# A change to a kernel

A Trainium2 kernel in raw Bass. Each change is traced through the code before it is run; then its result is given, and at the end why.

## The inputs

From the reference program:

~~~python
D_MODEL = 1024
BATCH = 1
SEQ = 1024
DEPTH = 2
CTX_LEN = 256
GRID_W = 64
GMLP_HEADS = 4
GMLP_HEAD_DIM = 64
GMLP_CHUNK = 128
W_A = GMLP_HEADS * GMLP_HEAD_DIM
DIFF_HEADS = 4
DIFF_HEAD_DIM = 64
DIFF_V_DIM = 2 * DIFF_HEAD_DIM
W_B = DIFF_HEADS * DIFF_V_DIM
CONV_GROUPS = 4
CONV_GROUP_DIM = 64
CONV_WIDTH = 3
W_C = CONV_GROUPS * CONV_GROUP_DIM
D_MIX = W_A + W_B + W_C
D_IN = 3 * W_A + 4 * W_B + 4 * W_C
KV_START = 3 * W_A + W_B
KV_END = KV_START + 2 * W_B
Q_BLOCK = 128
ROPE_BASE = 10000.0
ROPE_PAIRS = DIFF_HEAD_DIM // 4
EPS = 1e-6
kernel_name = "hybrid_parallel_heads_dit_trunk"
_drawn_inputs = setup_inputs
def setup_inputs(seed: int = 0) -> dict:
    key = jax.random.key(seed)
    ks = jax.random.split(key, 24)
    f32 = jnp.float32
    nrm = lambda k, shape, s: jax.random.normal(k, shape, f32) * s
    return {
        "x": nrm(ks[0], (BATCH, SEQ, D_MODEL), 1.0),
        "c": nrm(ks[1], (BATCH, D_MODEL), 1.0),
        "ctx": nrm(ks[2], (BATCH, CTX_LEN, D_MODEL), 1.0),
        "c_ctx": nrm(ks[3], (D_MODEL,), 1.0),
        "w_mod": nrm(ks[4], (DEPTH, D_MODEL, 3 * D_MODEL), 0.5 * D_MODEL ** -0.5),
        "b_mod": nrm(ks[5], (DEPTH, 3 * D_MODEL), 0.02),
        "norm_g": 1.0 + nrm(ks[6], (DEPTH, D_MODEL), 0.02),
        "w_in": nrm(ks[7], (DEPTH, D_MODEL, D_IN), D_MODEL ** -0.5),
        "w_out": nrm(ks[8], (DEPTH, D_MIX, D_MODEL), D_MIX ** -0.5),
        "sgu_norm_g": 1.0 + nrm(ks[9], (DEPTH, W_A), 0.02),
        "sgu_w": nrm(ks[10], (DEPTH, GMLP_HEADS, GMLP_CHUNK, GMLP_CHUNK), GMLP_CHUNK ** -0.5),
        "sgu_b": 1.0 + nrm(ks[11], (DEPTH, GMLP_HEADS, GMLP_CHUNK), 0.02),
        "lambda_q1": nrm(ks[12], (DEPTH, DIFF_HEAD_DIM), 0.1),
        "lambda_k1": nrm(ks[13], (DEPTH, DIFF_HEAD_DIM), 0.1),
        "lambda_q2": nrm(ks[14], (DEPTH, DIFF_HEAD_DIM), 0.1),
        "lambda_k2": nrm(ks[15], (DEPTH, DIFF_HEAD_DIM), 0.1),
        "subln_g": 1.0 + nrm(ks[16], (DEPTH, DIFF_V_DIM), 0.02),
        "conv_w": nrm(ks[17], (DEPTH, CONV_WIDTH, W_C), CONV_WIDTH ** -0.5),
        "conv_b": nrm(ks[18], (DEPTH, W_C), 0.02),
        "final_g": 1.0 + nrm(ks[19], (D_MODEL,), 0.02),
    }
def setup_inputs(seed=0):
    import zlib
    import numpy as np
    out = dict(_drawn_inputs(seed))
    spreads = {}
    factors = {'ctx': 2.97,
     'norm_g': 6.203,
     'sgu_norm_g': 64.0,
     'sgu_b': 64.0,
     'lambda_q1': 7.455,
     'lambda_k1': 5.764,
     'lambda_q2': 6.372,
     'lambda_k2': 8.0,
     'subln_g': 64.0,
     'conv_b': 63.278,
     'final_g': 8.046}
    for name, (base, spread) in spreads.items():
        noise = np.random.default_rng([zlib.crc32(name.encode()), seed]).standard_normal(out[name].shape)
        drawn = base * np.exp(spread * noise) if base else spread * noise
        out[name] = __import__('jax').numpy.asarray(drawn.astype(out[name].dtype))
    for name, factor in factors.items():
        out[name] = (out[name] * factor).astype(out[name].dtype)
    return out
~~~

## The kernel

This version passes the check below. Parts that the changes do not touch are left out, as marked.

~~~python
import math
from contextlib import ExitStack
import numpy as np
import concourse.bass as bass
from concourse import mybir
F32 = mybir.dt.float32
F32R = mybir.dt.float32r
ACT = mybir.ActivationFunctionType
ALU = mybir.AluOpType
AX = mybir.AxisListType
P = 128
D = 1024
KT = D // P
DEPTH = 2
CTX_TILES = 2
LAT_TILES = 8
TILES = CTX_TILES + LAT_TILES
ROWS = TILES * P
# ... lines 19 to 22 left out
EPS = 1e-6
GW = 512
COL_U, COL_AZ, COL_Q, COL_K, COL_V, COL_BZ, COL_CB, COL_CX = 0, 512, 768, 1280, 1792, 2304, 2816, 3328
GROUPS = [(COL_U, 512), (COL_AZ, 256), (COL_CB, 512), (COL_CX, 512), (COL_BZ, 512),
# ... lines 27 to 32 stand in the diff
def q_tiles(l):
    return list(range(TILES)) if l < DEPTH - 1 else list(range(CTX_TILES, TILES))
def row_chunks(l):
    c = [(0, 256, 0, 256), (256, 512, 1, 0), (768, 512, 2, 0)]
    return c if l < DEPTH - 1 else c[1:]
def lam_init(l):
# ... lines 39 to 44 stand in the diff
def key_turns(t):
# ... lines 46 to 51 stand in the diff
def prep_turns(l):
    return [(i, m, r0, r1) for i, turns in enumerate((q_turns(l), K_TURNS)) for m in range(2) for r0, r1 in turns]
def slot_plan(l):
    what = []
    for t in range(1, len(q_tiles(l)) + 1):
        if chunk_due(l, t - 2):
            what.append("values")
        what += ["turn"] * len(key_turns(q_tiles(l)[t - 1]))
    what.append("values")
    banks = [6 + n % 2 for n in range(len(what))]
# ... lines 62 to 65 left out
    for n, b in enumerate(banks):
        back = next(d for d in range(1, total + 1) if banks[(n - d) % total] == b)
        plan.append((what[n], b, back))
    return plan
def build(nc, x, c, ctx_in, c_ctx, w_mod, b_mod, norm_g, w_in, w_out, sgu_g, sgu_w, sgu_b,
          lq1, lk1, lq2, lk2, subln_g, conv_w, conv_b, final_g, cos_t, sin_t, out,
          x1_d, yT_d, bz_d, gate_d):
    with ExitStack() as st:
        def sb(name, shape, dt=F32):
# ... lines 75 to 84 stand in the diff
        ident = sb("ident", [P, P])
        ones = sb("ones", [P, P])
        cosT = sb("cosT", [P, LAT_TILES, HD])
        sinT = sb("sinT", [P, LAT_TILES, HD])
        vc = sb("vc", [P, DEPTH, V_ROWS])
        condT = sb("condT", [P, 2, KT])
        shA = sb("shA", [P, DEPTH, 2, 2, KT])
        stat = sb("stat", [P, 3, TILES])
# ... lines 93 to 96 left out
        Z = sb("Z", [P, 2, 2])
        rz = sb("rz", [P, 4, 2])
        ez = sb("ez", [P, TILES])
        PS = st.enter_context(nc.psum_tensor("PS", [P, 8, 512], F32))
        PF = PS[:, :, :].rearrange("p b n -> p (b n)")
        Hs = H[:, :].rearrange("p (s k n) -> p s k n", s=2, k=KT)
        X = QX[:, 0:TILES * D].rearrange("p (r d) -> p r d", d=D)
        XT = TILES * D
        uv = QX[:, 0:5120].rearrange("p (r n) -> p r n", n=512)
        az = QX[:, 5120:7680].rearrange("p (r n) -> p r n", n=256)
# ... lines 107 to 112 stand in the diff
        wraw = RAW[:, 0:KT * GW].rearrange("p (k n) -> p k n", k=KT)
        sguG = SM[:, 2048:2304]
        kst = H[:, 0:5120].rearrange("p (s m n) -> p s m n", s=2, m=2)
# ... lines 116 to 118 left out
        prob = RAW[:, :].rearrange("p (b m n) -> p b m n", b=2, m=2)
        rope = RAW[:, :].rearrange("p (b r n) -> p b r n", b=2, n=2 * P)
        def head_cols(h, off):
            return slice(off, off + P) if h is None else bass.ds(h * P + off, P)
        def swapped(h, i):
            if i == 0 and h is not None:
                return qkv[:, CTX_TILES:TILES, bass.ds(h * P + GW, P)]
            return SM[:, ROWS * i:ROWS * i + LAT_TILES * P].rearrange("p (r n) -> p r n", n=P)
# ... lines 127 to 135 stand in the diff
            "n_sq", "n_ms", "n_root", "n_rstd", "n_xn", "n_turned", "n_hi", "n_h", "sg_ms",
            "sg_root", "sg_rstd", "sg_in", "sgw_turned", "sgw_ready", "sg_full", "sg_free",
            "ya_ready", "cc_cx", "yc_ready", "yc_out", "bz_ready", "bz_out", "rope_mul",
            "rope_swap", "rope_ready", "ctx_qk", "v_hi", "v_lo", "gate_in", "y_hi", "y_lo", "n_lo"]
        own = [
# ... lines 141 to 143 left out
            "y_out", "bzh_in", "o_full", "o_z",
# ... lines 145 to 147 left out
        common = {n: sem(n) for n in shared + once}
        common["x_in"] = [sem(f"x_in{i}") for i in range(3)]
        common["y_in"] = [sem(f"y_in{i}") for i in range(4)]
        S = [{**common, **{n: sem(f"L{l}_{n}") for n in own}} for l in range(DEPTH)]
# ... lines 152 to 164 left out
        def _(sp):
            for l in range(DEPTH):
# ... lines 167 to 173 left out
                for i, a in enumerate((lq1, lk1, lq2, lk2)):
                    sp.dma_start(SM[:, 256 * l + HD * i:256 * l + HD * (i + 1)],
                                 a[l].partition_broadcast(P)).then_inc(vec_in, 16)
# ... lines 177 to 207 stand in the diff
            for l in range(DEPTH):
# ... lines 209 to 221 stand in the diff
                load_group(l, G_AZ)
# ... lines 223 to 228 stand in the diff
                for a in range(2):
                    sp.dma_start(yT_d[a, :, lo_row:ROWS].rearrange("p (r n) -> p r n", n=P),
                                 uv[:, ts[0]:TILES, 256 + P * a:256 + P * (a + 1)]).then_inc(s["y_out"], 16)
                load_group(l, G_Q)
                for i in range(2):
                    sp.wait_ge(s["yc_ready"], i + 1 + 2 * l)
                    sp.dma_start(yT_d[6 + i, :, lo_row:ROWS], SM[:, lo_row:ROWS]).then_inc(s["yc_out"], 16)
# ... lines 236 to 240 left out
                load_group(l, G_O0)
                with sp.Fori(0, HEADS) as h:
                    sp.wait_ge(s["v_lo"], h + (1 + 4 * l))
                    sp.dma_start(qkv[:, ts[0]:TILES, bass.ds(h * P + 2 * GW, P)],
                                 bz_d[bass.ds(h, 1), :, lo_row:ROWS].rearrange("o p (r n) -> p (o r) n", n=P)).then_inc(s["bzh_in"], 16)
                    sp.wait_ge(s["yb_ready"], h + 1)
                    sp.dma_start(yT_d[bass.ds(h + 2, 1), :, lo_row:ROWS].rearrange("o p (r n) -> p (o r) n", n=P),
                                 qkv[:, ts[0]:TILES, bass.ds(h * P, P)]).then_inc(s["y_out"], 16)
# ... lines 249 to 256 stand in the diff
                    o = XT + ROWS * (i % 4)
                    sp.dma_start(QX[:, o + lo_row:o + ROWS], yT_d[i, :, lo_row:ROWS]).then_inc(s["y_in"][i % 4], 16)
                if l == 0:
                    x0 = S[l]["x_in"][0]
                    sp.dma_start(X[:, 0:2, :], ctx_in[0].rearrange("(r p) d -> p r d", p=P)).then_inc(x0, 16)
                    sp.dma_start(X[:, 2:10, :], x[0].rearrange("(r p) d -> p r d", p=P)).then_inc(x0, 16)
                else:
                    sp.wait_ge(S[0]["x_out"], 16 * TILES)
                    sp.dma_start(X[:, 2:10, :], x1_d[2:10].rearrange("r p d -> p r d")).then_inc(s["x_in"][0], 16)
                load_group(l, G_O1)
                if l == 0:
                    load_group(l + 1, G_UV)
                    for n, r in enumerate(ts):
                        sp.wait_ge(s["o_x"], nq + n + 1)
                        sp.dma_start(x1_d[r], X[:, r, :]).then_inc(s["x_out"], 16)
                else:
                    sp.wait_ge(s["y_lo"], KT + 8 * l)
                    sp.dma_start(QX[:, XT + 1024:XT + 2048], final_g.partition_broadcast(P)).then_inc(s["fg_in"], 16)
                    for n, r in enumerate(ts):
                        sp.wait_ge(s["f_y"], n + 1)
                        sp.dma_start(out[0, P * n:P * (n + 1), :], X[:, r, :]).then_inc(s["f_out"], 16)
                    sp.wait_ge(s["f_out"], 16 * nq)
        @block.gpsimd
        def _(pool):
# ... lines 281 to 286 left out
            for l in range(DEPTH):
# ... lines 288 to 302 left out
                with pool.Fori(0, HEADS) as h:
                    full = 0
                    for n in range(nq):
                        if n + n0 >= CTX_TILES:
# ... lines 307 to 309 left out
                            nc.gpsimd.tensor_tensor(e1, e1, rz[:, 3, b:b + 1].to_broadcast([P, ROWS - P * LOW_KEYS]), ALU.mult).then_inc(s["comb_mul"], 1)
                            pool.wait_ge(s["comb_mul"], h * LAT_TILES + (full + 1))
                            nc.gpsimd.tensor_tensor(e0, e0, e1, ALU.add).then_inc(s["comb"], 1)
                            full += 1
                        if n == 0:
                            pool.wait_ge(s["v_hi"], h + (1 + 4 * l))
                            nc.gpsimd.tensor_tensor(vhl[:, 1, :, :], qkv[:, :, bass.ds(h * P + 2 * GW, P)],
                                                    vhl[:, 0, :, :].bitcast(F32), ALU.subtract).then_inc(s["v_lo"], 1)
# ... lines 318 to 324 left out
                    nc.gpsimd.tensor_tensor(y, y, SM[:, P * n0:ROWS].rearrange("p (r n) -> p r n", n=P), ALU.mult).then_inc(s["yb_ready"], 1)
        @block.tensor
        def _(pe):
            mm = nc.tensor.matmul
            pe.wait_ge(ident_ready, 3)
            pe.wait_ge(vec_in, 16 * 22)
            for l in range(DEPTH):
# ... lines 332 to 359 stand in the diff
                return mm(o, wt(1), mv(0), start=False, stop=stop)
            def rows_unit(bank, r, w, wait_n, last_of_group):
                for k in range(KT):
                    if wait_n is not None:
                        pe.wait_ge(w_lo, wait_n + k + 1)
                    t = three(PS[:, bank, 0:w], lambda i: Hs[:, i, k, P * r:P * (r + 1)],
# ... lines 366 to 369 left out
            def cols_unit(bank, ct, l, wait_n, last_of_group):
                for k in range(KT):
                    if wait_n is not None:
                        pe.wait_ge(w_lo, wait_n + k + 1)
                    for r0, n, b, o in row_chunks(l):
                        t = three(PS[:, bank + b, o:o + n], lambda i: W[:, i, k, P * ct:P * (ct + 1)],
                                  lambda i: Hs[:, i, k, r0:r0 + n], k == 0, k == KT - 1)
                    if last_of_group and k < KT - 1:
                        t.then_inc(w_used, 1)
                return t
            for l in range(DEPTH):
# ... lines 381 to 408 stand in the diff
                        u = ub[g] + ct
                        if u >= ub[G_CBC] + 2:
                            pe.wait_ge(s["p_free"], u - 1)
# ... lines 412 to 483 left out
                with pe.Fori(0, HEADS) as h:
# ... lines 485 to 517 left out
                    for t in range(1, nq + 1):
# ... lines 519 to 528 left out
                        for run in runs[2:]:
                            pe.wait_ge(s["comb"], h * LAT_TILES + (ts[t - 1] - CTX_TILES + 1))
# ... lines 531 to 540 left out
                for g in range(2):
                    for n, r in enumerate(ts):
                        u = nq * g + n
                        if u >= 5:
                            pe.wait_ge(s["o_z"], u - 4)
                        t = rows_unit(u % 5, r, GW, KT * (NG * l + G_O0 + g) if n == 0 else None, n == nq - 1)
                        t.then_inc(s["o_full"], 1)
        @block.scalar
        def _(act):
            A = nc.scalar.activation
            act.wait_ge(setup_turned, 1)
            A(condT[:, :, :], PS[:, 0, 128:144].rearrange("p (j k) -> p j k", j=2), ACT.Silu).then_inc(cond_ready, 1)
# ... lines 553 to 565 stand in the diff
                act.wait_ge(w_raw, 16 * (n + 1))
                for k in range(KT):
                    if n and k < KT - 1:
                        act.wait_ge(w_used, (KT - 1) * (n - 1) + k + 1)
# ... lines 570 to 598 stand in the diff
                    act.wait_ge(s["p_full"], n + 1)
                    A(uv[:, r, :], PS[:, n % 5, :], ACT.Gelu_apprx_tanh).then_inc(s["p_free"], 1)
                    act.wait_ge(s["p_free"], n + 1)
                    if n:
                        act.wait_ge(s["sg_sq"], n)
                    A(QX[:, 7680:7936], uv[:, r, 256:512], ACT.Square, accum_out=stat[:, 2, r:r + 1]).then_inc(s["sg_sq"], 1)
                act.wait_ge(s["sg_ms"], 1 + 1 * l)
                A(stat[:, 0, ts[0]:], stat[:, 0, ts[0]:], ACT.Sqrt).then_inc(s["sg_root"], 1)
                for n, r in enumerate(ts):
# ... lines 608 to 611 left out
                    A(az[:, r, :], PS[:, u % 5, 0:256], ACT.Silu).then_inc(s["p_free"], 1)
                for g in (G_CBC, G_CXZ, G_BZ):
                    for ct in range(4):
# ... lines 615 to 619 left out
                        if g == G_CBC:
                            A(cbc[:, ct, lo:], src, ACT.Copy).then_inc(s["p_free"], 1)
# ... lines 622 to 689 left out
                with act.Fori(0, HEADS) as h:
                    n = nprep
                    def exps(q, m):
                        w = 256 if ts[q] < CTX_TILES else ROWS
                        act.wait_ge(s[f"max{m}"], h * nq + (q + 1))
                        A(prob[:, q % 2, m, 0:w], PF[:, 1536 * m:1536 * m + w], ACT.Exp,
                          bias=nmax[:, m, q % 2:q % 2 + 1], accum_out=Z[:, m, q % 2:q % 2 + 1]).then_inc(s[f"exp{m}"], 1)
                    def turned_hi(q, k0, k1, n):
                        c0 = (ts[q] - chunk_of(ts[q])[0]) * P
# ... lines 699 to 742 left out
                else:
                    for n, r in enumerate(ts):
                        act.wait_ge(s["o_x"], nq + n + 1)
                        if n:
                            act.wait_ge(s["f_sq"], n)
                        A(QX[:, XT + 2048:XT + 3072], X[:, r, :], ACT.Square, accum_out=stat[:, 0, r:r + 1]).then_inc(s["f_sq"], 1)
                        act.wait_ge(s["f_ms"], n + 1)
                        A(stat[:, 1, r:r + 1], stat[:, 1, r:r + 1], ACT.Sqrt).then_inc(s["f_root"], 1)
        @block.vector
        def _(dve):
            V = nc.vector
            dve.wait_ge(vec_in, 16 * 22)
            for l in range(DEPTH):
                lv = SM[:, 256 * l:256 * (l + 1)].rearrange("p (a b n) -> p a b n", a=2, b=2)
                o = SM[:, 512 + P * l:512 + P * (l + 1)].rearrange("p (a n) -> p a n", a=2)
                V.tensor_tensor(o, lv[:, :, 0, :], lv[:, :, 1, :], ALU.mult).then_inc(lam_dve, 1)
                dve.wait_ge(lam_dve, 2 * l + 1)
                V.reduce_sum(lamE[:, l, 0:2], o, AX.X).then_inc(lam_dve, 1)
            for l in range(DEPTH):
                dve.wait_ge(lam_exp, l + 1)
                V.scalar_tensor_tensor(out=nlam[:, l:l + 1], in0=lamE[:, l, 3:4], scalar=lam_init(l), in1=lamE[:, l, 2:3],
                                       op0=ALU.subtract, op1=ALU.subtract).then_inc(lam_dve, 1)
            dve.wait_ge(setup_turned, 1)
            dve.wait_ge(cond_ready, 1)
            V.tensor_copy(vc[:, :, :], PS[:, 0, 0:128].rearrange("p (l v) -> p l v", l=2)[:, :, 0:V_ROWS]).then_inc(setup_cols, 1)
# ... lines 768 to 774 stand in the diff
                                    vc[:, l, 8 * part:8 * part + 8].unsqueeze(1).to_broadcast([P, 2, KT]), ALU.add).then_inc(mod_cols, 1)
                dve.wait_ge(mod_cols, 3 * l + 2)
# ... lines 777 to 826 stand in the diff
                dve.wait_ge(s["sg_root"], 1 + 1 * l)
                V.reciprocal(stat[:, 0, ts[0]:], stat[:, 0, ts[0]:]).then_inc(s["sg_rstd"], 1)
                dve.wait_ge(s["sg_rstd"], 1 + 1 * l)
                dve.wait_ge(s["sg_in"], 32 + 32 * l)
                for r in ts:
                    V.scalar_tensor_tensor(out=uv[:, r, 256:512], in0=uv[:, r, 256:512], scalar=stat[:, 0, r:r + 1],
                                           in1=sguG[:, :], op0=ALU.mult, op1=ALU.mult).then_inc(s["sg_v"], 1)
                split_lo(l, G_CBC)
                half = nq // 2
                for hh in range(4):
                    for i in range(2):
# ... lines 838 to 840 left out
                        V.scalar_tensor_tensor(out=u, in0=PS[:, 6 + i, 0:half * HD].rearrange("p (r n) -> p r n", n=HD),
                                               scalar=vc[:, l, V_SB + hh:V_SB + hh + 1], in1=u, op0=ALU.add, op1=ALU.mult).then_inc(s["sg_free"], 1)
                dve.wait_ge(s["sg_free"], 8 + 8 * l)
                dve.wait_ge(s["p_free"], ub[G_CBC])
                V.tensor_tensor(uv[:, ts[0]:, 0:256], uv[:, ts[0]:, 0:256], az[:, ts[0]:, :], ALU.mult).then_inc(s["ya_ready"], 1)
                split_lo(l, G_CXZ)
                for i in range(2):
                    dve.wait_ge(s["p_free"], ub[G_CXZ] + i + 1)
# ... lines 849 to 854 stand in the diff
                    dve.wait_ge(s["cc_cx"], i + 1 + 2 * l)
                    if i:
                        dve.wait_ge(s["yc_out"], 16 * i + 32 * l)
                    V.tensor_scalar(acc[:, lo:], t[:, lo:], tap[1], vc[:, l, V_CB + i:V_CB + i + 1], ALU.mult, ALU.add).then_inc(s["conv"], 1)
                    nconv += 1
                    for a, b in ([(0, 256), (256, ROWS)] if l == 0 else [(256, ROWS)]):
                        for j, (oa, ob, ia, ib) in enumerate(((a + 1, b, a, b - 1), (a, b - 1, a + 1, b))):
                            dve.wait_ge(s["conv"], nconv)
                            V.scalar_tensor_tensor(out=acc[:, oa:ob], in0=t[:, ia:ib], scalar=tap[2 * j], in1=acc[:, oa:ob],
                                                   op0=ALU.mult, op1=ALU.add).then_inc(s["conv"], 1)
                            nconv += 1
                    dve.wait_ge(s["conv"], nconv)
                    V.tensor_tensor(acc[:, lo:], acc[:, lo:], cbc[:, i, lo:], ALU.mult).then_inc(s["conv"], 1)
# ... lines 868 to 870 left out
                    V.tensor_tensor(acc[:, lo:], acc[:, lo:], cxz[:, i, lo:], ALU.mult).then_inc(s["yc_ready"], 1)
# ... lines 872 to 911 left out
                with dve.Fori(0, HEADS) as h:
# ... lines 913 to 934 left out
                    def turned_lo(q, k0, k1, n):
                        c0 = (ts[q] - chunk_of(ts[q])[0]) * P
# ... lines 937 to 986 left out
                for g in range(2):
                    for n, r in enumerate(ts):
# ... lines 989 to 998 left out
                        V.tensor_tensor(z, PS[:, u % 5, :], SM[:, D * j + GW * g:D * j + GW * (g + 1)], ALU.mult).then_inc(s["o_z"], 1)
                        dve.wait_ge(s["o_z"], u + 1)
                        xs = X[:, r, GW * g:GW * (g + 1)]
                        V.tensor_tensor(xs, xs, z, ALU.add).then_inc(s["o_x"], 1)
                        if g == 1 and l == DEPTH - 1:
# ... lines 1004 to 1009 left out
                            V.scalar_tensor_tensor(out=X[:, r, :], in0=X[:, r, :], scalar=stat[:, 1, r:r + 1],
                                                   in1=QX[:, XT + 1024:XT + 2048], op0=ALU.mult, op1=ALU.mult).then_inc(s["f_y"], 1)
# ... lines 1012 to 1025 left out
def kernel(**inputs):
# ... lines 1027 to 1029 left out
    arrays, args = {}, []
    cos, sin = rope_tables()
    for name, a in [(n, np.ascontiguousarray(inputs[n])) for n in _INS] + [("cos_t", cos), ("sin_t", sin)]:
        arrays[f"in_{name}"] = a
# ... lines 1034 to 1040 stand in the diff
    return r.results[0]["out_0"]
~~~

## The check

Each version is built for the chip and then run in the instruction-level simulator with its race detector on. The run must end, and the outputs must be finite and agree with the reference within bounds. A version can fail by a data race, a semaphore race, a deadlock, NaN or inf, wrong values, a read of memory that it has not written, or a refusal by the build. The simulator fills memory that was never written with NaN and refuses most reads of bytes that still belong to an earlier tile.

## Change 1, to the kernel above

~~~diff
--- before.py
+++ after.py
@@ -27,6 +27,7 @@
           (COL_Q, 512), (COL_K, 512), (COL_V, 512), (0, 512), (512, 512)]
 G_UV, G_AZ, G_CBC, G_CXZ, G_BZ, G_Q, G_K, G_V, G_O0, G_O1 = range(10)
 NG = len(GROUPS)
+NORM_BANKS = [(0, 7), (5, 6, 7)]
 NORM_CHUNKS = [(0, 2), (2, 6), (6, 10)]
 SC = 1.0 / math.sqrt(HD)
 V_BSH, V_BSC, V_G, V_SUB, V_CW, V_CB, V_SB, V_ROWS = 0, 8, 16, 24, 25, 31, 33, 37
@@ -39,6 +40,8 @@
     return 0.8 - 0.6 * math.exp(-0.3 * l)
 def q_turns(l):
     return [(0, 4), (4, 8), (8, 10)] if l < DEPTH - 1 else [(2, 6), (6, 10)]
+WM_COLS, WM_SLOTS = 1024, 8
+WM_TILES = KT * 3 * D // WM_COLS
 K_TURNS = [(0, 4), (4, 8), (8, 10)]
 LOW_KEYS = 6
 PREP_BANKS = (0, 1, 2, 6, 7)
@@ -46,6 +49,10 @@
     return [(0, 2)] if t < CTX_TILES else [(0, 4), (4, LOW_KEYS), (LOW_KEYS, TILES)]
 def chunk_of(t):
     return (0, 2) if t < 2 else ((2, 6) if t < 6 else (6, 10))
+def norm_order(l):
+    return NORM_CHUNKS if l == 0 else NORM_CHUNKS[1:] + NORM_CHUNKS[:1]
+def n_xn_due(l, i):
+    return sum(b - a for a, b in norm_order(l)[:i + 1])
 def chunk_due(l, n):
     t = q_tiles(l)[n] if n >= 0 else None
     return chunk_of(t) if t is not None and chunk_of(t)[1] == t + 1 else None
@@ -75,10 +82,10 @@
             return st.enter_context(nc.sbuf_tensor(name, shape, dt))
         def sem(name):
             return st.enter_context(nc.semaphore(name))
-        with nc.sbuf_tensor("WM", [P, 15360], F32) as WM:
-            pass
         H = sb("H", [P, 2 * KT * ROWS], F32R)
         QX = sb("QX", [P, TILES * 3 * GW])
+        with nc.sbuf_tensor("WM", [P, WM_SLOTS, WM_COLS], F32) as WM:
+            pass
         W = sb("W", [P, 2, KT, GW], F32R)
         RAW = sb("RAW", [P, 4 * ROWS])
         SM = sb("SM", [P, ROWS + LAT_TILES * P])
@@ -107,6 +114,8 @@
         cbc = QX[:, 7680:12800].rearrange("p (c n) -> p c n", c=4)
         cxz = QX[:, 12800:15360].rearrange("p (c n) -> p c n", c=2)
         ws_in = QX[:, 12800:13312].rearrange("p (h n) -> p h n", h=4)
+        mod_row = QX[0:2, XT + 3072:XT + 5120]
+        gate_row = [SM[0:2, D * (1 - l):D * (2 - l)] for l in range(DEPTH)]
         wsT = QX[:, 13312:13824].rearrange("p (h n) -> p h n", h=4)
         bzs = QX[:, 0:5120].rearrange("p (c n) -> p c n", c=4)
         qkv = QX[:, :].rearrange("p (r n) -> p r n", n=3 * GW)
@@ -127,9 +136,9 @@
         vec_in, tab_in = sem("vec_in"), sem("tab_in")
         ident_ready, setup_turned, setup_cols = sem("ident_ready"), sem("setup_turned"), sem("setup_cols")
         cond_ready, lam_dve, lam_exp = sem("cond_ready"), sem("lam_dve"), sem("lam_exp")
-        wm_in = [sem(f"wm_in{b}") for b in range(5)]
+        wm_in = [sem(f"wm_in{b}") for b in range(WM_SLOTS)]
         wm_used, mod_sums, mod_rows = sem("wm_used"), sem("mod_sums"), sem("mod_rows")
-        mod_turned, mod_cols, gate_sums = sem("mod_turned"), sem("mod_cols"), sem("gate_sums")
+        mod_turned, mod_cols = sem("mod_turned"), sem("mod_cols")
         gate_rows, gate_out, bgate_in = sem("gate_rows"), sem("gate_out"), sem("bgate_in")
         w_raw, w_hi, w_lo, w_used = sem("w_raw"), sem("w_hi"), sem("w_lo"), sem("w_used")
         shared = [
@@ -177,31 +186,35 @@
             sp.dma_start(RAW[0:8, 512:640], c[0].rearrange("(n p) -> n p", p=P)).then_inc(vec_in, 16)
             sp.dma_start(RAW[8:16, 512:640], c_ctx.rearrange("(n p) -> n p", p=P)).then_inc(vec_in, 16)
             def load_gate_bias(l):
-                sp.dma_start(RAW[:, 3 * D:4 * D], b_mod[l, 2 * D:3 * D].partition_broadcast(P)).then_inc(bgate_in, 16)
-            def store_gates(l):
-                for j in range(2):
-                    sp.wait_ge(gate_rows, 4 * l + 2 * j + 2)
-                    sp.dma_start(gate_d[l, j], RAW[:, 4 * D:5 * D]).then_inc(gate_out, 16)
-            for j in range(DEPTH * KT):
-                if j >= 5:
-                    sp.wait_ge(wm_used, j - 4)
-                sp.dma_start(WM[:, 3 * D * (j % 5):3 * D * (j % 5 + 1)],
-                             w_mod[j // KT, P * (j % KT):P * (j % KT + 1), :]).then_inc(wm_in[j % 5], 16)
-                if j == 4:
+                sp.dma_start(gate_row[l], b_mod[l, 2 * D:3 * D].partition_broadcast(2)).then_inc(bgate_in, 16)
+            load_gate_bias(0)
+            xv = x[0].rearrange("(r p) d -> p r d", p=P)
+            for j in range(DEPTH * WM_TILES):
+                k, c0 = j % WM_TILES // 3, WM_COLS * (j % 3)
+                if j >= WM_SLOTS:
+                    sp.wait_ge(wm_used, j - WM_SLOTS + 1)
+                sp.dma_start(WM[:, j % WM_SLOTS, :],
+                             w_mod[j // WM_TILES, P * k:P * (k + 1), c0:c0 + WM_COLS]).then_inc(wm_in[j % WM_SLOTS], 16)
+                if j == 8:
+                    sp.dma_start(X[:, 0:2, :], ctx_in[0].rearrange("(r p) d -> p r d", p=P)).then_inc(S[0]["x_in"][0], 16)
+                if j == 11:
+                    sp.dma_start(X[:, 2:6, :], xv[:, 0:4, :]).then_inc(S[0]["x_in"][1], 16)
+                if j == 15:
+                    sp.dma_start(X[:, 6:10, :], xv[:, 4:8, :]).then_inc(S[0]["x_in"][2], 16)
+                if j == 20:
+                    sp.wait_ge(lam_dve, 2 * DEPTH)
+                    load_gate_bias(1)
+                if j == WM_TILES + 4:
                     sp.wait_ge(setup_turned, 1)
-                    load_gate_bias(0)
+                    sp.dma_start(wraw[:, :, 0:GW], w_in[0, :, 0:GW].rearrange("(k p) n -> p k n", p=P)).then_inc(w_raw, 16)
+                if j == WM_TILES + 12:
                     sp.dma_start(cosT[:, :, :], cos_t).then_inc(tab_in, 16)
                     sp.dma_start(sinT[:, :, :], sin_t).then_inc(tab_in, 16)
-                if j == KT + 4:
-                    store_gates(0)
-                    load_gate_bias(1)
-            store_gates(1)
+                    sp.wait_ge(gate_rows, 2)
+                    sp.dma_start(gate_d[0], gate_row[0]).then_inc(gate_out, 16)
             def load_group(l, g):
                 n = NG * l + g
-                if n:
-                    sp.wait_ge(w_lo, KT * n)
-                else:
-                    sp.wait_ge(gate_out, 16 * 2 * DEPTH)
+                sp.wait_ge(w_lo, KT * n)
                 col, w = GROUPS[g]
                 src = (w_out if g >= G_O0 else w_in)[l, :, col:col + w]
                 sp.dma_start(wraw[:, :, 0:w], src.rearrange("(k p) n -> p k n", p=P)).then_inc(w_raw, 16)
@@ -209,13 +222,6 @@
                 s = S[l]
                 ts = q_tiles(l)
                 nq, lo_row = len(ts), ts[0] * P
-                if l == 0:
-                    load_group(l, G_UV)
-                    sp.wait_ge(wm_used, DEPTH * KT)
-                    sp.dma_start(X[:, 0:2, :], ctx_in[0].rearrange("(r p) d -> p r d", p=P)).then_inc(s["x_in"][0], 16)
-                    xv = x[0].rearrange("(r p) d -> p r d", p=P)
-                    sp.dma_start(X[:, 2:6, :], xv[:, 0:4, :]).then_inc(s["x_in"][1], 16)
-                    sp.dma_start(X[:, 6:10, :], xv[:, 4:8, :]).then_inc(s["x_in"][2], 16)
                 if l:
                     sp.wait_ge(S[l - 1]["sg_v"], len(q_tiles(l - 1)))
                 sp.dma_start(sguG[:, :], sgu_g[l].partition_broadcast(P)).then_inc(s["sg_in"], 16)
@@ -223,6 +229,9 @@
                 sp.wait_ge(s["n_lo"], 8 * len(NORM_CHUNKS) + 24 * l)
                 sp.dma_start(ws_in, sgu_w[l].rearrange("h p q -> p h q")).then_inc(s["sg_in"], 16)
                 load_group(l, G_CBC)
+                if l == 0:
+                    sp.wait_ge(gate_rows, 4)
+                    sp.dma_start(gate_d[1], gate_row[1]).then_inc(gate_out, 16)
                 load_group(l, G_CXZ)
                 load_group(l, G_BZ)
                 sp.wait_ge(s["ya_cols"], 6 if l == 0 else 4)
@@ -249,8 +258,9 @@
                 sp.wait_ge(s["y_out"], 16 * HEADS + 32)
                 sp.wait_ge(s["yc_out"], 32 + 32 * l)
                 sp.wait_ge(s["slot_free"], HEADS * len(slot_plan(l)) + len(prep_turns(l)))
+                sp.wait_ge(gate_out, 32)
                 for j in range(2):
-                    sp.dma_start(SM[:, D * j:D * (j + 1)], gate_d[l, j]).then_inc(s["gate_in"], 16)
+                    sp.dma_start(SM[:, D * j:D * (j + 1)], gate_d[l, j].partition_broadcast(P)).then_inc(s["gate_in"], 16)
                 for i in range(KT):
                     if i >= 4:
                         sp.wait_ge(s["y_lo"], i - 3 + 8 * l)
@@ -332,28 +342,23 @@
                 nc.tensor.transpose(PS[:, 0, 64 * l:64 * l + V_ROWS], RAW[0:V_ROWS, 256 * l:256 * l + P],
                                     ident[0:V_ROWS, 0:V_ROWS])
             nc.tensor.transpose(PS[:, 0, 128:144], RAW[0:16, 512:640], ident[0:16, 0:16]).then_inc(setup_turned, 1)
+            def mod_tile(j):
+                k, c = j % WM_TILES // 3, j % 3
+                pe.wait_ge(wm_in[j % WM_SLOTS], 16 * (j // WM_SLOTS + 1))
+                for b in range(2):
+                    t = mm(PS[0:2, 1 + 2 * c + b, :], condT[:, :, k], WM[:, j % WM_SLOTS, 512 * b:512 * (b + 1)],
+                           start=(k == 0), stop=(k == KT - 1))
+                t.then_inc(wm_used, 1)
+            def mod_turn(l):
+                pe.wait_ge(mod_rows, 4 * (l + 1))
+                for n in range(16):
+                    t = nc.tensor.transpose(PS[:, 7, 2 * n:2 * n + 2], mod_row[:, P * n:P * (n + 1)], ident[0:2, 0:2])
+                t.then_inc(mod_turned, 1)
             pe.wait_ge(cond_ready, 1)
-            for l in range(DEPTH):
-                if l:
-                    pe.wait_ge(mod_rows, 6 * l)
-                    pe.wait_ge(gate_rows, 4 * l)
-                for k in range(KT):
-                    j = KT * l + k
-                    pe.wait_ge(wm_in[j % 5], 16 * (j // 5 + 1))
-                    for b in range(6):
-                        o = 3 * D * (j % 5) + 512 * b
-                        last = mm(PS[0:2, 1 + b, :], condT[:, :, k], WM[:, o:o + 512], start=(k == 0), stop=(k == KT - 1))
-                    last.then_inc(wm_used, 1)
-                pe.wait_ge(mod_rows, 6 * l + 6)
-                for n in range(16):
-                    last = nc.tensor.transpose(PS[:, 7, 2 * n:2 * n + 2], RAW[0:2, P * n:P * (n + 1)], ident[0:2, 0:2])
-                last.then_inc(mod_turned, 1)
-                for j in range(2):
-                    for b in range(2):
-                        if j:
-                            pe.wait_ge(gate_rows, 4 * l + 2 * (j - 1) + b + 1)
-                        mm(PS[:, 1 + b, :], ident[0:2, j:j + 1].to_broadcast([2, P]), RAW[0:2, 2 * D + 512 * b:2 * D + 512 * (b + 1)],
-                           start=True, stop=True).then_inc(gate_sums, 1)
+            for j in range(WM_TILES):
+                mod_tile(j)
+            mod_turn(0)
+            pe.wait_ge(gate_rows, 2)
             def three(o, wt, mv, start, stop):
                 mm(o, wt(0), mv(0), start=start, stop=False)
                 mm(o, wt(0), mv(1), start=False, stop=False)
@@ -381,28 +386,46 @@
                 s = S[l]
                 ts = q_tiles(l)
                 nq, ub, lo_row = len(ts), unit_base(l), ts[0] * P
+                banks = NORM_BANKS[l]
+                order = [(c, k) for c in norm_order(l) for k in range(KT)]
                 if l == 0:
-                    pe.wait_ge(mod_cols, DEPTH * 2)
-                    pe.wait_ge(gate_rows, 4 * DEPTH)
+                    pe.wait_ge(mod_cols, 3)
+                def norm_turn(n):
+                    (a, b), k = order[n]
+                    if k == 0:
+                        pe.wait_ge(s["n_xn"], 10 * l + n_xn_due(l, n // KT))
+                    if n >= len(banks):
+                        pe.wait_ge(s["n_h"], n - len(banks) + 1 + 24 * l)
+                    for r in range(a, b):
+                        t = nc.tensor.transpose(PS[:, banks[n % len(banks)], P * (r - a):P * (r - a + 1)],
+                                                X[:, r, P * k:P * (k + 1)], ident[:, :])
+                    t.then_inc(s["n_turned"], 1)
+                if l == 0:
+                    for n in range(WM_TILES):
+                        norm_turn(n)
+                        mod_tile(WM_TILES + n)
+                    turns = []
                 else:
-                    pe.wait_ge(S[l - 1]["o_z"], 2 * len(q_tiles(l - 1)))
-                for ci, (a, b) in enumerate(NORM_CHUNKS):
-                    for k in range(KT):
-                        if k == 0:
-                            pe.wait_ge(s["n_xn"], b + 10 * l)
-                        if ci:
-                            pe.wait_ge(s["n_lo"], KT * (ci - 1) + k + 1 + 24 * l)
-                        for r in range(a, b):
-                            t = nc.tensor.transpose(PS[:, k, P * (r - a):P * (r - a + 1)], X[:, r, P * k:P * (k + 1)], ident[:, :])
-                        t.then_inc(s["n_turned"], 1)
-                pe.wait_ge(s["n_lo"], KT * len(NORM_CHUNKS) + 24 * l)
+                    for n in range(KT):
+                        norm_turn(n)
+                    turns = list(range(KT, 3 * KT))
                 for g in (G_UV, G_AZ):
                     for n, r in enumerate(ts):
                         u = ub[g] + n
+                        for i in range(3):
+                            if turns:
+                                norm_turn(turns.pop(0))
                         if u >= 5:
                             pe.wait_ge(s["p_free"], u - 4)
+                        if g == G_UV:
+                            pe.wait_ge(s["n_lo"], 24 * l + KT * (norm_order(l).index(chunk_of(r)) + 1))
                         t = rows_unit(u % 5, r, GROUPS[g][1], KT * (NG * l + g) if n == 0 else None, n == nq - 1)
                         t.then_inc(s["p_full"], 1)
+                        if (l, g, n) == (0, G_UV, 0):
+                            mod_turn(1)
+                if l == 0:
+                    pe.wait_ge(mod_cols, 6)
+                    pe.wait_ge(gate_rows, 4)
                 pe.wait_ge(s["p_free"], ub[G_CBC])
                 for g in (G_CBC, G_CXZ, G_BZ):
                     for ct in range(4):
@@ -553,13 +576,26 @@
             act.wait_ge(lam_dve, 2 * DEPTH)
             for l in range(DEPTH):
                 A(lamE[:, l, 2:4], lamE[:, l, 0:2], ACT.Exp).then_inc(lam_exp, 1)
-            for l in range(DEPTH):
-                act.wait_ge(wm_used, KT * (l + 1))
+            def norm_stats(l):
+                s, done = S[l], 0
+                for i, (a, b) in enumerate(norm_order(l)):
+                    if l == 0:
+                        act.wait_ge(s["x_in"][i], 16)
+                    for r in range(a, b):
+                        if l:
+                            act.wait_ge(S[l - 1]["o_x"], len(q_tiles(l - 1)) + r + 1)
+                        if done:
+                            act.wait_ge(s["n_sq"], done + 10 * l)
+                        A(QX[:, XT:XT + D], X[:, r, :], ACT.Square, accum_out=stat[:, 0, r:r + 1]).then_inc(s["n_sq"], 1)
+                        done += 1
+                    act.wait_ge(s["n_ms"], i + 1 + 3 * l)
+                    A(stat[:, 1, a:b], stat[:, 1, a:b], ACT.Sqrt).then_inc(s["n_root"], 1)
+            def copy_mod_rows(l):
+                act.wait_ge(wm_used, WM_TILES * (l + 1))
                 if l:
-                    act.wait_ge(gate_rows, 4 * l)
                     act.wait_ge(mod_turned, l)
-                for b in range(6):
-                    A(RAW[0:2, 512 * b:512 * (b + 1)], PS[0:2, 1 + b, :], ACT.Copy).then_inc(mod_rows, 1)
+                for b in range(4):
+                    A(mod_row[:, 512 * b:512 * (b + 1)], PS[0:2, 1 + b, :], ACT.Copy).then_inc(mod_rows, 1)
             def split_hi(l, g):
                 n = NG * l + g
                 w = GROUPS[g][1]
@@ -570,29 +606,29 @@
                     elif n:
                         act.wait_ge(*group_end(*divmod(n - 1, NG)))
                     A(W[:, 0, k, 0:w], wraw[:, k, 0:w], ACT.Copy).then_inc(w_hi, 1)
-            split_hi(0, G_UV)
+            norm_stats(0)
+            copy_mod_rows(0)
             for l in range(DEPTH):
                 s = S[l]
                 ts = q_tiles(l)
                 nq, ub = len(ts), unit_base(l)
                 lo = ts[0] * P
-                for ci, (a, b) in enumerate(NORM_CHUNKS):
-                    if l == 0:
-                        act.wait_ge(s["x_in"][ci], 16)
-                    for r in range(a, b):
-                        if l:
-                            act.wait_ge(S[l - 1]["o_x"], len(q_tiles(l - 1)) + r + 1)
-                        if r:
-                            act.wait_ge(s["n_sq"], r + 10 * l)
-                        A(QX[:, XT:XT + D], X[:, r, :], ACT.Square, accum_out=stat[:, 0, r:r + 1]).then_inc(s["n_sq"], 1)
-                    act.wait_ge(s["n_ms"], ci + 1 + 3 * l)
-                    A(stat[:, 1, a:b], stat[:, 1, a:b], ACT.Sqrt).then_inc(s["n_root"], 1)
-                for ci, (a, b) in enumerate(NORM_CHUNKS):
-                    j = 1 if ci == 0 else 0
-                    for k in range(KT):
-                        act.wait_ge(s["n_turned"], KT * ci + k + 1 + 24 * l)
-                        A(Hs[:, 0, k, P * a:P * b], PS[:, k, 0:P * (b - a)], ACT.Identity,
-                          scale=shA[:, l, 1, j, k:k + 1], bias=shA[:, l, 0, j, k:k + 1]).then_inc(s["n_hi"], 1)
+                if l:
+                    norm_stats(l)
+                else:
+                    act.wait_ge(mod_cols, 3)
+                for n, ((a, b), k) in enumerate([(c, k) for c in norm_order(l) for k in range(KT)]):
+                    j = 1 if a < CTX_TILES else 0
+                    w = P * (b - a)
+                    act.wait_ge(s["n_turned"], n + 1 + 24 * l)
+                    if n >= 4:
+                        act.wait_ge(s["n_lo"], n - 3 + 24 * l)
+                    A(QX[:, XT + 1024 + 512 * (n % 4):XT + 1024 + 512 * (n % 4) + w], PS[:, NORM_BANKS[l][n % len(NORM_BANKS[l])], 0:w],
+                      ACT.Identity, scale=shA[:, l, 1, j, k:k + 1], bias=shA[:, l, 0, j, k:k + 1]).then_inc(s["n_h"], 1)
+                if l == 0:
+                    act.wait_ge(wm_used, DEPTH * WM_TILES)
+                    split_hi(l, G_UV)
+                    copy_mod_rows(1)
                 for n, r in enumerate(ts):
                     if n == nq - 1:
                         split_hi(l, G_AZ)
@@ -768,7 +804,25 @@
             dve.wait_ge(setup_cols, 1)
             for l in range(DEPTH):
                 V.tensor_scalar(gsub[:, l:l + 1], vc[:, l, V_SUB:V_SUB + 1], 1.0 - lam_init(l), None, ALU.mult).then_inc(setup_cols, 1)
-            for l in range(DEPTH):
+            def norm_scale(l):
+                s, done = S[l], 0
+                for i, (a, b) in enumerate(norm_order(l)):
+                    dve.wait_ge(s["n_sq"], n_xn_due(l, i) + 10 * l)
+                    V.tensor_scalar(stat[:, 1, a:b], stat[:, 0, a:b], 1.0 / D, EPS, ALU.mult, ALU.add).then_inc(s["n_ms"], 1)
+                    dve.wait_ge(s["n_root"], i + 1 + 3 * l)
+                    V.reciprocal(stat[:, 1, a:b], stat[:, 1, a:b]).then_inc(s["n_rstd"], 1)
+                    dve.wait_ge(s["n_rstd"], i + 1 + 3 * l)
+                    if l:
+                        dve.wait_ge(S[l - 1]["x_out"], 16 * TILES)
+                    for r in range(a, b):
+                        V.tensor_scalar(X[:, r, :], X[:, r, :], stat[:, 1, r:r + 1], None, ALU.mult).then_inc(s["n_xn"], 1)
+            def add_gates(l):
+                dve.wait_ge(bgate_in, 16 * (l + 1))
+                dve.wait_ge(wm_used, WM_TILES * (l + 1))
+                for b in range(2):
+                    g = gate_row[l][:, 512 * b:512 * (b + 1)]
+                    V.tensor_tensor(g, PS[0:2, 5 + b, :], g, ALU.add).then_inc(gate_rows, 1)
+            def mod_columns(l):
                 dve.wait_ge(mod_turned, l + 1)
                 for part in range(2):
                     V.tensor_tensor(shA[:, l, part, :, :], PS[:, 7, 16 * part:16 * part + 16].rearrange("p (k j) -> p j k", j=2),
@@ -777,50 +831,32 @@
                 V.scalar_tensor_tensor(out=shA[:, l, 1, :, :], in0=shA[:, l, 1, :, :], scalar=1.0,
                                        in1=vc[:, l, V_G:V_G + 8].unsqueeze(1).to_broadcast([P, 2, KT]),
                                        op0=ALU.add, op1=ALU.mult).then_inc(mod_cols, 1)
-                dve.wait_ge(bgate_in, 16 * (l + 1))
-                for j in range(2):
-                    for b in range(2):
-                        n = 4 * l + 2 * j + b
-                        dve.wait_ge(gate_sums, n + 1)
-                        if b == 0 and n:
-                            dve.wait_ge(gate_out, 16 * (n // 2))
-                        V.tensor_tensor(RAW[:, 4 * D + 512 * b:4 * D + 512 * (b + 1)], PS[:, 1 + b, :],
-                                        RAW[:, 3 * D + 512 * b:3 * D + 512 * (b + 1)], ALU.add).then_inc(gate_rows, 1)
             def split_lo(l, g):
                 n = NG * l + g
                 w = GROUPS[g][1]
                 for k in range(KT):
                     dve.wait_ge(w_hi, KT * n + k + 1)
                     V.tensor_tensor(W[:, 1, k, 0:w], wraw[:, k, 0:w], W[:, 0, k, 0:w].bitcast(F32), ALU.subtract).then_inc(w_lo, 1)
-            split_lo(0, G_UV)
+            norm_scale(0)
+            add_gates(0)
+            mod_columns(0)
             for l in range(DEPTH):
                 s = S[l]
                 ts = q_tiles(l)
                 nq, ub = len(ts), unit_base(l)
                 lo = ts[0] * P
-                for ci, (a, b) in enumerate(NORM_CHUNKS):
-                    dve.wait_ge(s["n_sq"], b + 10 * l)
-                    V.tensor_scalar(stat[:, 1, a:b], stat[:, 0, a:b], 1.0 / D, EPS, ALU.mult, ALU.add).then_inc(s["n_ms"], 1)
-                    dve.wait_ge(s["n_root"], ci + 1 + 3 * l)
-                    V.reciprocal(stat[:, 1, a:b], stat[:, 1, a:b]).then_inc(s["n_rstd"], 1)
-                    dve.wait_ge(s["n_rstd"], ci + 1 + 3 * l)
-                    for r in range(a, b):
-                        if l:
-                            dve.wait_ge(S[l - 1]["x_out"], 16 * TILES)
-                        V.tensor_scalar(X[:, r, :], X[:, r, :], stat[:, 1, r:r + 1], None, ALU.mult).then_inc(s["n_xn"], 1)
-                for ci, (a, b) in enumerate(NORM_CHUNKS):
-                    j = 1 if ci == 0 else 0
-                    for k in range(KT):
-                        n = KT * ci + k
-                        w = P * (b - a)
-                        ht = QX[:, XT + 1024 + 512 * (k % 4):XT + 1024 + 512 * (k % 4) + w]
-                        dve.wait_ge(s["n_hi"], n + 1 + 24 * l)
-                        if n >= 4:
-                            dve.wait_ge(s["n_lo"], n - 3 + 24 * l)
-                        V.tensor_scalar(ht, PS[:, k, 0:w], shA[:, l, 1, j, k:k + 1], shA[:, l, 0, j, k:k + 1],
-                                        ALU.mult, ALU.add).then_inc(s["n_h"], 1)
-                        dve.wait_ge(s["n_h"], n + 1 + 24 * l)
-                        V.tensor_tensor(Hs[:, 1, k, P * a:P * b], ht, Hs[:, 0, k, P * a:P * b].bitcast(F32), ALU.subtract).then_inc(s["n_lo"], 1)
+                if l:
+                    norm_scale(l)
+                for n, ((a, b), k) in enumerate([(c, k) for c in norm_order(l) for k in range(KT)]):
+                    ht = QX[:, XT + 1024 + 512 * (n % 4):XT + 1024 + 512 * (n % 4) + P * (b - a)]
+                    dve.wait_ge(s["n_h"], n + 1 + 24 * l)
+                    V.tensor_copy(Hs[:, 0, k, P * a:P * b], ht).then_inc(s["n_hi"], 1)
+                    dve.wait_ge(s["n_hi"], n + 1 + 24 * l)
+                    V.tensor_tensor(Hs[:, 1, k, P * a:P * b], ht, Hs[:, 0, k, P * a:P * b].bitcast(F32), ALU.subtract).then_inc(s["n_lo"], 1)
+                if l == 0:
+                    split_lo(0, G_UV)
+                    add_gates(1)
+                    mod_columns(1)
                 split_lo(l, G_AZ)
                 dve.wait_ge(s["sg_sq"], nq)
                 V.tensor_scalar(stat[:, 0, ts[0]:], stat[:, 2, ts[0]:], 1.0 / 256, EPS, ALU.mult, ALU.add).then_inc(s["sg_ms"], 1)
@@ -849,6 +885,8 @@
                     V.tensor_tensor(cbc[:, 2 + i, lo:], cbc[:, 2 + i, lo:], cxz[:, i, lo:], ALU.mult).then_inc(s["cc_cx"], 1)
                 split_lo(l, G_BZ)
                 nconv = 0
+                if l == 0:
+                    dve.wait_ge(gate_out, 32)
                 for i in range(2):
                     t, acc = cbc[:, 2 + i, :], SM[:, 0:ROWS]
                     tap = [vc[:, l, V_CW + 2 * j + i:V_CW + 2 * j + i + 1] for j in range(3)]
@@ -1034,7 +1072,7 @@
         args.append(nc.dram_tensor(f"in_{name}", a.shape, mybir.dt.from_np(a.dtype), kind="ExternalInput").ap())
     args.append(nc.dram_tensor("out_0", (1, LAT_TILES * P, D), F32, kind="ExternalOutput").ap())
     for name, shape in (("x1_d", (TILES, P, D)), ("yT_d", (KT, P, ROWS)), ("bz_d", (HEADS, P, ROWS)),
-                        ("gate_d", (DEPTH, 2, P, D))):
+                        ("gate_d", (DEPTH, 2, D))):
         args.append(nc.dram_tensor(name, shape, F32, kind="Internal").ap())
     build(nc, *args)
     r = _run(nc, [arrays], core_ids=[0])
~~~

### Trace

1. Hunks in order.
 - Constants: `NORM_BANKS`, `WM_COLS, WM_SLOTS = 1024, 8`, `WM_TILES = 8*3072/1024 = 24`, `norm_order`, `n_xn_due`.
 - SBUF: `WM` moves behind `H` and `QX`.
 - Views: `mod_row` is QX[0:2, 13312:15360]. `gate_row[0]` is SM[0:2, 1024:2048] and `gate_row[1]` is SM[0:2, 0:1024].
 - Semaphores: eight `wm_in`; `gate_sums` is gone.
 - SP: 48 weight tiles, with the X, bias, first-W and table loads and a gate store interleaved. `gate_d` becomes two rows per layer, broadcast on load.
 - PE: `mod_tile` on banks 1..6, `mod_turn` on bank 7, norm transposes on banks 0/7 (layer 0) or 5/6/7 (layer 1), mixed with the units.
 - ACT: `norm_stats`, `copy_mod_rows`, and Identity into the QX scratch.
 - DVE: `norm_scale`, `add_gates`, `mod_columns`, a copy into `Hs`, and a `gate_out` wait before the convolution.

2. Does the new `WM` alias live data? It takes 8*1024*4 = 32768 bytes after `QX`. `W` takes 2*8*512*4 = 32768 bytes at the place given back, so `WM` lies exactly under `W`. The first write of `W` is `split_hi(0, G_UV)`, behind `act.wait_ge(wm_used, DEPTH * WM_TILES)`, which is 48. The low half follows `w_hi`. X loads and `RAW` no longer lie under `WM`, so the removed wait before the X loads is not missed.

3. Slot reuse: tile 8 goes to slot 0 after `wm_used` 1, and tile 47 to slot 7 after `wm_used` 40, which means tile 39 was consumed. PE waits `wm_in[j % 8] >= 16 * (j // 8 + 1)`: 16 for tile 0, 64 for tile 24, 96 for tile 47. Each reload follows the previous use, so one DMA at most is in flight per slot semaphore.

4. First W load at j == 28: it writes RAW[:, 0:4096] after `setup_turned`, when PE has finished with the vectors in RAW. `w_raw` 16 belongs to this load alone, because the next load waits `w_lo` 8.

5. Gate bias. `load_gate_bias(0)` is issued before the tile loop, and `load_gate_bias(1)` at j == 20 after `sp.wait_ge(lam_dve, 2 * DEPTH)`. Both do `.then_inc(bgate_in, 16)`.
 The memory question for SM[0:2, 0:1024]: lambda vectors lie at 0:512 and products at 512:768. `lam_dve` 4 comes after the second `reduce_sum`, so those reads are over. That overlap is safe.

6. The semaphore question: what may have incremented `bgate_in` when DVE passes `dve.wait_ge(bgate_in, 16 * (l + 1))` with l = 0?
 DVE's order is lambda work, `norm_scale(0)`, then this wait. SP reaches j == 20 after `wm_used` 13, because j - 8 + 1 = 13. `wm_used` 13 needs only `wm_in`, `cond_ready` and the earlier PE waits. `lam_dve` 4 precedes the bias wait in DVE's own stream.
 No printed wait on SP's path from the first bias load to the second names `bgate_in`, or anything that follows DVE's wait on it. The first such event is `gate_rows` 2, which SP awaits only at j == 36.

7. The two bias DMAs can therefore be in flight together, and the threshold 16 can be reached by increments of either. The Trainium skill's DMA page states that completion is not FIFO per issuing engine, and that two in-flight DMAs sharing a semaphore let a wait pass before the first has landed. Issue order on SP does not close this.
 Before the change, `load_gate_bias(1)` followed `store_gates(0)`, which waited `gate_rows` 4, and those adds came after DVE's bias wait. The change dropped that ordering. By `bgate_in` 16 alone, DVE would then also read `gate_row[0]` without a sure order after its DMA.

8. Layer 0 PSUM. `norm_turn(0)` writes bank 0 and turn 1 writes bank 7, after `mod_cols` 3; DVE has then read both the setup columns and bank 7, and `cond_ready` covers ACT's read. Turn n waits `n_h >= n - 1`, so turn 2 follows the read of turn 0. `mod_tile(24)` starts on banks 1 and 2 after `mod_rows` 4 and `gate_rows` 2. No bank has two engines at once.

9. End of the layer 0 norm: unit 0 writes bank 0 behind `w_lo` 8, which DVE signals after `n_lo` 24 and hence `n_h` 24. `mod_turn(1)` then waits `mod_rows` 8, so ACT has read banks 1..4 before unit 1 writes bank 1. Banks 5, 6 and 7 are protected before later groups by `mod_cols` 6 and `gate_rows` 4.

10. Layer 1 progress: PE issues turns 0..7, then three before each unit. Units 0..4 take turns 8..22, and unit 5 takes turn 23 before its `p_free` 1 wait. ACT finishes 24 Identities before its first Gelu, and turn 23 is not behind a Gelu. Unit 0 needs `n_lo` 32, that is 24 + 8 for chunk (2,6); unit 4 needs 40. Both are reachable.
 `uv` overlays X, but ACT has waited `n_turned` 48 before any Gelu writes there.
 The removed `o_z` wait is replaced through `n_xn`: DVE waits `x_out` 160, which needs every `o_x`.

11. Scratch: Square uses QX 10240:11264, the Identity outputs 11264:13312, `mod_row` from 13312. They are disjoint. Identity n waits `n_lo` n - 3, so each of four slots is drained first. `wsT` and `cxz` overlay `mod_row`; the `wsT` writer is in left-out lines, while PE's `mod_turn(1)` sits right after unit 0.

12. Gate stores: each follows its two adds. The convolution writes SM[:, 0:1280] only after DVE's `gate_out` 32, which is the total of both stores. SP waits the same 32 before reading `gate_d`. No partial wait on `gate_out` exists.

13. SP progress at j == 36: `gate_rows` 2 needs `wm_used` 24, `bgate_in` and the X loads at j = 8, 11, 15, all issued earlier. No cycle appears.

14. Weighing: allocation, banks, scratch and progress hold on the printed lines. The one open place is `bgate_in` 16, which two unordered DMAs can satisfy. It stands in the structure on every schedule, even if timing usually lets the first load finish long before. Forecast: the detector should report a semaphore race there; a pass remains possible if it takes the two SP loads as ordered.

Verdict before the run: it fails with a semaphore race (chance of passing: 27 in 100).

### Result

The version failed with a semaphore race.

~~~text
SemaphoreRace: DVE (I-8249) waits for semaphore $123 bgate_in >= 16, which can be met by SP (I-74) (incremented it to 16) and also by SP (I-113) (incremented it to 32): on hardware the wait may pass after either.
~~~

## Trying a fix

Step 7 found this. I-8249 is DVE's `bgate_in >= 16` wait in `add_gates(0)`, I-74 SP's `load_gate_bias(0)`, I-113 `load_gate_bias(1)` at `j == 20`. The second load must follow the first's full 16; a `bgate_in` wait on SP supplies that without another semaphore.

~~~diff
--- before.py
+++ after.py
@@ -204,4 +204,5 @@
                 if j == 20:
                     sp.wait_ge(lam_dve, 2 * DEPTH)
+                    sp.wait_ge(bgate_in, 16)
                     load_gate_bias(1)
                 if j == WM_TILES + 4:
~~~

The increment to 32 now comes after all of the first load's increments, so a pass of the wait for 16 means that `gate_row[0]` has landed. No deadlock follows: the first load is issued before the tile loop and waits on nothing DVE must do later. Counts and space stay the same. `gate_out`, also fed by two stores, is only awaited at its total of 32. The remaining risk is a second fault, likely around left-out users of `SM` or `wsT`. Chance of passing: 77 in 100.

The patched version passed the check.

The pass confirms that SP's wait for 16 orders the second increment behind the first load's; it was not run on a chip. The patch cures the fault. It gives up the overlap of the two bias loads, and holds SP's later issues until the first lands. The cause's "The second load must follow the first's full 16" is too strong: a semaphore per load also closes it. That the wait causes no deadlock is confirmed for this check.

## Why change 1 failed

An increment that a wait for at least a count did not count is safe when it is ordered after the wait, or after the increments that the wait counted. The old code had the first order: `store_gates(0)`, with its wait for `gate_rows` 4, stood between the two loads.

For a chip, the Trainium skill's DMA page warns against two in-flight DMAs sharing a semaphore, and says HWDGE posts 16 − k at once. The same page says a semaphore write lands after every earlier write from that engine. Weight tiles of 128 partitions use 16 engines, so `wm_used` 13 likely implies that the first bias has landed. That reading disagrees with the message's "on hardware"; not run.

The trace in hindsight. The forecast was right; steps 6 and 7 decided it.

Step 6 is false at "The first such event is `gate_rows` 2, which SP awaits only at j == 36". PE waits `gate_rows` 2 before `mod_tile(24)`, and SP at j == 32 waits `wm_used` 32 − 7 = 25, so j == 32 is first. It is still after j == 20, so the finding stands.

Step 7's "can therefore be in flight together" never weighed `wm_used` 13 against the engine-wide order of semaphore writes; a doubt, left open for a chip. Step 2 is false at "X loads and `RAW` no longer lie under `WM`": the old `WM` took 15360*4 = 61440 bytes at the place given back to `H`, which takes 81920, so neither `QX` nor `RAW` lay under it. Its conclusion stands, because X was never under `WM`.

Step 9 is false at "behind `w_lo` 8": `rows_unit` waits `w_lo` k + 1 for each k, so unit 0 first writes bank 0 behind `w_lo` 1. DVE signals that one too only after `n_lo` 24, so the bank is still safe.

Step 11 rested on left-out `wsT` lines. The patched version's pass settles the conclusions of steps 8 to 13 for the simulator.

To carry over. When a change moves a second DMA on a shared semaphore ahead of an early wait, check that the DMA's issue still depends on that wait having passed; otherwise order it behind the first DMA's full count, or give each load its own semaphore.
